# A change to a kernel

A Trainium2 kernel in Tile. Each change is traced through the code before it is run; then its result is given, and at the end why.

## The inputs

From the reference program:

~~~python
D_MODEL = 2048
BATCH = 1
SEQ = 256
DEPTH = 1
MEM_LEN = 256
RMS_EPS = 1e-6
DN_HEAD_DIM = 128
DN_WIDTH = D_MODEL // 2
DN_HEADS = DN_WIDTH // DN_HEAD_DIM
DN_CONV = 4
DN_CHUNK = 64
RW_HEAD_DIM = 64
RW_WIDTH = D_MODEL - DN_WIDTH
RW_HEADS = RW_WIDTH // RW_HEAD_DIM
RW_DECAY_LORA = 64
RW_AAA_LORA = 64
RW_GATE_LORA = 128
RW_GN_EPS = 64e-5
DN_COLS = 4 * DN_WIDTH + 2 * DN_HEADS
RW_COLS = 3 * RW_WIDTH + RW_DECAY_LORA + RW_AAA_LORA + RW_GATE_LORA
IN_COLS = DN_COLS + RW_COLS
XA_HEADS = 4
XA_HEAD_DIM = 128
XA_WIDTH = XA_HEADS * XA_HEAD_DIM
FFN_HIDDEN = 4 * D_MODEL
GROUP_WIDTH = 128
HEAD_DIM = 128
D_GMLP = D_MODEL // 4
D_SB = D_MODEL // 4
D_MIX = D_GMLP + D_SB
N_GMLP_GROUPS = D_GMLP // GROUP_WIDTH
N_SB_HEADS = D_SB // HEAD_DIM
N_MIX_GROUPS = D_MIX // GROUP_WIDTH
D_IN = 2 * D_GMLP + 3 * D_SB
SPLIT_POINTS = (D_GMLP, 2 * D_GMLP, 2 * D_GMLP + D_SB, 2 * D_GMLP + 2 * D_SB)
CHUNK = 128
Q_BLOCK = 128
N_GROUPS = 4
EXPERTS_PER_GROUP = 8
TOP_K = 2
def setup_inputs(seed=0):
    out = dict(first_inputs(seed))
    for name, value in second_inputs(seed + 1).items():
        if name != "x":
            out[name + "_2"] = value
    return out
def setup_inputs(seed=0):
    import zlib
    import numpy as np
    out = dict(_drawn_inputs(seed))
    spreads = {}
    factors = {'dn_norm_w': 4.649,
     'rw_w2': 8.0,
     'rw_a2': 3.218,
     'rw_k_k': 5.137,
     'rw_k_a': 4.595,
     'rw_ln_w': 5.496,
     'rw_ln_b': 6.326,
     'xa_norm_w': 8.0,
     'mem_norm_w': 8.0,
     'ffn_norm_w': 2.835,
     'norm1_g_2': 6.053,
     'gm_norm_g_2': 8.0,
     'gm_bs_2': 4.02,
     'q_norm_g_2': 8.0,
     'k_norm_g_2': 8.0,
     'out_norm_g_2': 5.765,
     'norm2_g_2': 4.299,
     'b_group_2': 8.0,
     'b_route_2': 8.0}
    for name, (base, spread) in spreads.items():
        noise = np.random.default_rng([zlib.crc32(name.encode()), seed]).standard_normal(out[name].shape)
        drawn = base * np.exp(spread * noise) if base else spread * noise
        out[name] = jnp.asarray(drawn.astype(out[name].dtype))
    for name, factor in factors.items():
        out[name] = (out[name] * factor).astype(out[name].dtype)
    return out
~~~

## The kernel

This version passes the check below. Parts that the changes do not touch are left out, as marked.

~~~python
from contextlib import ExitStack
import numpy as np
import concourse.bacc as bacc
import concourse.bass as bass
import concourse.tile as tile
from concourse import bass_utils, mybir
from concourse._compat import with_exitstack
F32 = mybir.dt.float32
F32R = mybir.dt.float32r
I32 = mybir.dt.int32
U32 = mybir.dt.uint32
AF = mybir.ActivationFunctionType
# ... lines 13 to 20 left out
def _units(w, cols=512, kc=4):
# ... lines 22 to 66 left out
    same = half[:, None] == half[None, :]
# ... lines 68 to 93 left out
    add("ebase", row(np.tile([64, 128, 192], 32)))
    CST["second"] = (first, off - first)
    return np.ascontiguousarray(np.concatenate(parts, axis=1))
def pack(i):
# ... lines 98 to 104 left out
    dn = lambda t, h: w[:, t * 1024 + h * 128: t * 1024 + h * 128 + 128]
# ... lines 106 to 109 left out
    cols = []
# ... lines 111 to 133 left out
    gu = np.concatenate([f("w_gate_2")[0], f("w_up_2")[0]], axis=2)
# ... lines 135 to 141 left out
class Prog:
    def __init__(self, ctx, tc, ins, out, dumps=None):
        self.ctx, self.tc, self.nc, self.ins, self.out = ctx, tc, tc.nc, ins, out
        self.dumps = dumps or {}
    def pool(self, name, bufs=1, space=None):
        kw = {"space": space} if space else {}
        return self.ctx.enter_context(self.tc.tile_pool(name=name, bufs=bufs, **kw))
    def c(self, name):
        if name in ("st", "inc"):
            return self.c("scm")[:, 128:192] if name == "st" else self.c("scm")[:, 192:256]
        o, n = CST[name]
        first = CST["second"][0]
        return self.cst2[:, o - first:o - first + n] if o >= first else self.cst[:, o:o + n]
# ... lines 155 to 157 left out
    def dump(self, name, ap):
        if name in self.dumps:
            self.nc.sync.dma_start(self.dumps[name], ap)
# ... lines 161 to 163 left out
        self.rawp = self.pool("raw", 3)
# ... lines 165 to 176 left out
        self.mxp = ctx.enter_context(self.tc.tile_pool(name="mx", bufs=1, space=PSUM))
        self.mxbufs = tags
        self.mxtag = next(iter(tags))
    def mx(self, tag=None):
        tag = tag or self.mxtag
        return self.mxp.tile([128, 512], F32, tag=tag, name="mx", bufs=self.mxbufs[tag])
    def acc(self):
        return self.accp.tile([128, 1024], F32, tag="acc", name="acc")
    def mm(self, out, lhsT, rhs, start=True, stop=True):
        return self.nc.tensor.matmul(out, lhsT=lhsT, rhs=rhs, start=start, stop=stop, skip_group_check=True)
# ... lines 187 to 195 left out
        for _ in range(3):
# ... lines 197 to 204 left out
    def wsplit(self, src, ncol):
        nc = self.nc
        nk = src.shape[1]
        r = self.rawp.tile([128, 2048], F32, tag="raw", name="raw")
        nc.sync.dma_start(r[:, :nk * ncol], src.rearrange("p a c -> p (a c)"))
        kper = 1024 // ncol if 1024 % ncol == 0 else 2
        for j in range(0, nk, kper):
# ... lines 212 to 214 left out
            rs = r[:, j * ncol:j * ncol + n]
# ... lines 216 to 219 left out
    def gemm_To(self, srcs, uh, ul, outs, widths):
        ncol = sum(widths)
        kg = srcs[0].shape[1]
        nk = kg * len(srcs)
        offs = [sum(widths[:j]) for j in range(len(widths))]
        for g, src in enumerate(srcs):
# ... lines 226 to 242 left out
        for g, src in enumerate(srcs):
# ... lines 244 to 261 left out
        for tb in range(2):
# ... lines 263 to 314 left out
        ps = self.mx()
# ... lines 316 to 334 left out
    def rw_small(self, acc):
        nc = self.nc
        P = self.rwp
        raw = P.tile([128, 3, 257], F32, tag="praw", name="praw", bufs=2)
# ... lines 339 to 368 left out
        self.bias = b
    def rw_unit(self, u, praw, oT):
        nc = self.nc
        P = self.rwp
# ... lines 373 to 384 left out
        ps = self.mx()
# ... lines 386 to 395 left out
        nc.scalar.activation(pi, cs, AF.Exp, bias=self.bias[:, 0:1], scale=EXPM05)
        px, pw = pwx[:, :, 0:64], pwx[:, :, 1:65]
        pc = pwx[:, :, 64:65]
        ps = self.mx()
# ... lines 400 to 405 left out
        kk = t1()
        nc.scalar.activation(kk, k, AF.Copy, scale=pc_("k_k"))
        sq = t1()
        nc.scalar.activation(sq, kk, AF.Square)
        ps = self.mx()
# ... lines 411 to 422 left out
        rk = t1()
        nc.vector.scalar_tensor_tensor(rk, r, self.rwc[:, 2, u:u + 1], k2, ALU.mult, ALU.mult)
        ps = self.mx()
# ... lines 426 to 429 left out
        for nm, src, sc in (("vt", v, 1.0), ("ktt", kt, 1.0), ("btt", bb, -1.0)):
# ... lines 431 to 490 left out
        ps = self.mx()
# ... lines 492 to 494 left out
        ps = self.mx()
        self.mm(ps[:, 0:256], self.c("hones"), sq)
        rs = t2()
        nc.scalar.activation(rs, ps[:, 0:256], AF.Ln, bias=self.bias[:, 1:2], scale=1.0 / 64.0)
        nc.scalar.activation(rs, rs, AF.Exp, scale=-0.5)
# ... lines 500 to 502 left out
        ps = self.mx()
        self.mm(ps[:, 0:256], lora[:, 1], self.sg)
        nc.vector.tensor_tensor(oT[:, 8 + u], y, ps[:, 0:256], ALU.mult)
    def dn_gates(self, acc):
        nc = self.nc
        P = self.dnp
        gT = P.tile([16, 256], F32, tag="sqq", name="gT", bufs=1)
        nc.scalar.copy(gT, acc[0:16, 0:256])
        ps = self.mx()
        for tb in range(2):
# ... lines 513 to 516 left out
        G = lambda tag: P.tile([128, 2, 8], F32, tag=tag, name=tag, bufs=1)
# ... lines 518 to 520 left out
        nc.scalar.activation(e, ax, AF.Exp, scale=-1.0)
        nc.scalar.activation(e, e, AF.Ln, bias=self.bias[:, 2:3])
# ... lines 523 to 530 left out
        ps = self.mx()
# ... lines 532 to 570 left out
    def dn_head(self, h, kq, vz, oT):
        nc = self.nc
        P = self.dnp
# ... lines 574 to 590 left out
        nc.scalar.activation(s2, yy, AF.Tanh, scale=0.5)
        nc.vector.scalar_tensor_tensor(s2, s2, 1.0, yy, ALU.add, ALU.mult)
        ps = self.mx()
        for j, src in ((0, 0), (1, 2)):
# ... lines 595 to 600 left out
        for tb in range(2):
# ... lines 602 to 605 left out
        for tb in range(2):
            self.mm(psq[:, tb:tb + 1], sq[:, tb * 128:tb * 128 + 128], self.ones[:, 0:1], start=(tb == 0))
        S = lambda tag: self.smp.tile([128, 2], F32, tag=tag, name=tag)
        xk, ik, rk2, sv, sn, skd = S("xk"), S("ik"), S("rk2"), S("sv"), S("sn"), S("skd")
        nc.vector.tensor_scalar(xk, kss, 4e-6, None, ALU.add)
        rk = self.rsqrt(xk, 2, "d")
# ... lines 612 to 619 left out
        for tb in range(2):
            nc.scalar.activation(vt[:, tb], p4[:, 1, tb], AF.Copy, scale=sv[:, tb:tb + 1])
            nc.vector.tensor_scalar(kd[:, tb], p4[:, 0, tb], skd[:, tb:tb + 1], None, ALU.mult)
        ps = self.mx()
# ... lines 624 to 628 left out
        at = P.tile([128, 2, 64], F32, tag="dat", name="dat")
        for tb in range(2):
# ... lines 631 to 636 left out
        for n in range(4):
# ... lines 638 to 640 left out
            if n:
# ... lines 642 to 647 left out
                nc.scalar.activation(t1[tr_], ps[tr_, 128:256], AF.Copy, scale=self.egc[tr_, tb, h:h + 1])
# ... lines 649 to 658 left out
            if n < 3:
                p2 = self.mx()
                self.mm(p2[:, 0:128], kd[tr_, tb], vn[tr_])
                ns = P.tile([128, 128], F32, tag="dst", name="dst")
                if n:
                    nc.vector.scalar_tensor_tensor(ns, st, self.egl[:, hf, tb, h:h + 1], p2[:, 0:128], ALU.mult, ALU.add)
                else:
                    nc.vector.tensor_copy(ns, p2[:, 0:128])
# ... lines 667 to 669 left out
        for tb in range(2):
            nc.scalar.activation(jk[:, tb], ot[:, tb], AF.Square, accum_out=oss[:, tb:tb + 1])
        fx = S("fx")
        nc.vector.scalar_tensor_tensor(fx, oss, 1.0 / 128.0, qs, ALU.mult, ALU.add)
        fr = self.rsqrt(fx, 2, "e")
        ps = self.mx()
        for tb in range(2):
            nc.scalar.activation(ot[:, tb], ot[:, tb], AF.Copy, scale=fr[:, tb:tb + 1])
            self.tr(ps[:, tb * 128:tb * 128 + 128], ot[:, tb])
        nc.vector.scalar_tensor_tensor(oT[:, h], ps[:, 0:256], self.dnw, zz, ALU.mult, ALU.mult)
    def load_rows(self):
        nc = self.nc
        self.dnrow = self.cp.tile([128, 16], F32, name="dnrow")
        nc.sync.dma_start(self.dnrow, self.ins["dnrow"].partition_broadcast(128).rearrange("p a c -> p (a c)"))
        self.dnw = self.cp.tile([128, 1], F32, name="dnw")
        nc.vector.tensor_scalar(self.dnw, self.p("dn_w"), 0.5, None, ALU.mult)
    def norm_T(self, src, w, uh, ul):
        nc = self.nc
        rs = self.rstd(src)
        for tb in range(2):
            for q in range(2):
                s = slice(q * 1024, q * 1024 + 1024)
                if q:
                    nc.scalar.activation(src[:, tb, s], src[:, tb, s], AF.Copy, scale=rs[:, tb:tb + 1])
                else:
                    nc.vector.tensor_scalar(src[:, tb, s], src[:, tb, s], rs[:, tb:tb + 1], None, ALU.mult)
        self.to_T([src[:, tb] for tb in range(2)], w, uh, ul)
    def mod_init(self):
# ... lines 698 to 700 left out
        nc.sync.dma_start(sc[:, 0], self.ins["c"])
        nc.scalar.activation(sc[:, 1], sc[:, 0], AF.Tanh, scale=0.5)
# ... lines 703 to 705 left out
    def mod_half(self, j):
# ... lines 707 to 709 left out
        nc.sync.dma_start(a[0:2], self.ins["bmod"][j])
        for k in range(16):
            w = self.modp.tile([128, 1024], F32, tag="mraw", name="mraw")
            nc.sync.dma_start(w, self.ins["wmod"][j, k])
            nc.vector.scalar_tensor_tensor(a, w, self.silc[:, k:k + 1], a, ALU.mult, ALU.add)
        for g in range(2):
# ... lines 716 to 719 left out
            nc.vector.tensor_reduce(self.modc[:, j // 2, o:o + 4], ps.rearrange("p (c x) -> p c x", c=4),
                                    mybir.AxisListType.X, ALU.add)
    def row_bcast(self, col, dst):
        nc = self.nc
        for g in range(4):
            ps = self.mx()
            for c in range(4):
                k = g * 4 + c
                self.mm(ps[:, c * 128:c * 128 + 128], col[:, k:k + 1].to_broadcast([128, 128]), self.ident, start=(c == 0))
            nc.vector.tensor_copy(dst[:, g * 512:g * 512 + 512], ps)
    def phase1(self):
        self.bp = self.pool("b16", 3)
        with ExitStack() as ctx:
            self.psum(ctx, 0, {"acc": 2, "rwa": 2, "rwb": 2, "dn": 2})
            self.smp = ctx.enter_context(self.tc.tile_pool(name="small1", bufs=3))
            self.rwp = ctx.enter_context(self.tc.tile_pool(name="rwp", bufs=1))
            self.dnp = ctx.enter_context(self.tc.tile_pool(name="dnp", bufs=2))
            return self.mixers()
    def mixers(self):
        nc = self.nc
        b16 = self.b16
        xt = b16()
        for tb in range(2):
            for q in range(2):
                nc.sync.dma_start(xt[:, tb, q * 1024:q * 1024 + 1024], self.ins["x"][tb * 128:tb * 128 + 128, q * 1024:q * 1024 + 1024])
# ... lines 745 to 747 left out
        uh, ul = r16(b16(F32R)), r16(b16(F32R))
        self.norm_T(xt, lambda c: self.p("mix_w", c), uh, ul)
        oT = r16(b16())
        acc, acg = self.mx("acc"), self.mx("dn")
        self.gemm_To([self.ins["win_s"][g] for g in range(4)], uh, ul, [acc[:, 0:256], acc[:, 256:512], acg[:16, 0:256]],
                     (128, 128, 16))
        self.mxtag = "dn"
        self.rw_small(acc)
        self.dn_gates(acg)
        rw, cur = [], None
        gemm = lambda q: self.gemm_T2([self.ins["win"][q, g] for g in range(2)], uh, ul)
        for u in range(8):
            while len(rw) < 3 * u + 3:
                acc = gemm(len(rw) // 2)
                for b in range(2):
# ... lines 763 to 765 left out
                    nc.scalar.copy(praw[:, len(rw) % 3, 1:257], acc[:, b * 256:b * 256 + 256])
                    rw.append(praw)
# ... lines 768 to 771 left out
    def b16(self, dt=F32):
        return self.bp.tile([128, 2, D], dt, tag="b16", name="b16")
    def cols(self, q):
        return slice(q * 512, q * 512 + 512)
    def final_piece(self, q):
        nc = self.nc
        for tb in range(2):
            hs = self.h[:, tb, self.cols(q)]
            nc.scalar.activation(self.mx(), hs, AF.Square, accum_out=self.ss1[:, tb, q:q + 1])
            nc.vector.tensor_tensor(hs, hs, self.wf[:, self.cols(q)], ALU.mult)
            nc.scalar.activation(self.mx(), hs, AF.Square, accum_out=self.ss2[:, tb, q:q + 1])
    def final_init(self):
        self.wf = self.row_slot()
        self.nc.sync.dma_start(self.wf, self.ins["wf"].partition_broadcast(128).rearrange("p a c -> p (a c)"))
        self.ss1 = self.smp.tile([128, 2, 4], F32, tag="ss1", name="ss1", bufs=1)
        self.ss2 = self.smp.tile([128, 2, 4], F32, tag="ss2", name="ss2", bufs=1)
    def add_h(self, acc, q, scale=None):
        nc = self.nc
        for tb in range(2):
            hs = self.h[:, tb, self.cols(q)]
            if scale is None:
                nc.vector.tensor_tensor(hs, acc[:, tb * 512:tb * 512 + 512], hs, ALU.add)
            else:
                nc.vector.scalar_tensor_tensor(hs, acc[:, tb * 512:tb * 512 + 512], scale[:, tb:tb + 1], hs, ALU.mult, ALU.add)
    def mem_kv(self):
# ... lines 797 to 804 left out
        for tb in range(2):
            t = self.rawp.tile([128, 2048], F32, tag="raw", name="raw")
            nc.sync.dma_start(t, self.ins["mem"][tb * 128:tb * 128 + 128])
            mt.append(t)
            self.sumsq(t, ss[:, tb])
        rs = self.rstd_from(ss)
        for tb in range(2):
            nc.scalar.activation(mt[tb], mt[tb], AF.Copy, scale=rs[:, tb:tb + 1])
        mh, ml = r16(self.b16(F32R)), r16(self.b16(F32R))
        self.to_T(mt, lambda c: self.p("mem_w", c), mh, ml)
        for j in range(2):
            acc = self.gemm_T2([self.ins["wk"][j, g] for g in range(2)], mh, ml)
            nc.scalar.copy(self.kT[:, 2 * j:2 * j + 2], acc.rearrange("p (h t) -> p h t", h=2))
        accs = [self.mx(), self.mx()]
        self.gemm_No([self.ins["wv"][g] for g in range(4)], mh, ml, accs)
        for tb in range(2):
            nc.scalar.copy(self.vm[:, tb], accs[tb])
    def xattn(self):
        nc = self.nc
        r16 = lambda a: a.rearrange("p b (k t) -> p (b k) t", t=256)
        with ExitStack() as ctx:
            P = ctx.enter_context(self.tc.tile_pool(name="xa", bufs=2))
            uh, ul = r16(self.b16(F32R)), r16(self.b16(F32R))
            self.to_T([self.h[:, 0], self.h[:, 1]], lambda c: self.p("xa_w", c), uh, ul)
            rs = self.rstd(self.h)
            sc = self.smp.tile([128, 2], F32, tag="xsc", name="xsc")
            nc.vector.tensor_scalar(sc, rs, 128.0 ** -0.5, None, ALU.mult)
            nsc = self.smp.tile([128, 2], F32, tag="xnsc", name="xnsc")
            nc.vector.tensor_scalar(nsc, sc, -1.0, None, ALU.mult)
            acc = self.gemm_T([self.ins["wq"][g] for g in range(4)], uh, ul)
            qT = P.tile([128, 4, 256], F32, tag="qT", name="qT", bufs=1)
            nc.scalar.copy(qT, acc.rearrange("p (h t) -> p h t", h=4))
            xh = P.tile([128, 4, 256], F32R, tag="xh", name="xh", bufs=1)
            xl = P.tile([128, 4, 256], F32R, tag="xl", name="xl", bufs=1)
            for h in range(4):
# ... lines 840 to 842 left out
                S = lambda tag: self.smp.tile([128, 2], F32, tag=tag, name=tag)
                mxv, nb, sm, ri = S("xmx"), S("xnb"), S("xsm"), S("xri")
                nc.vector.tensor_reduce(mxv, ps.rearrange("p (b m) -> p b m", b=2), mybir.AxisListType.X, ALU.max)
                nc.vector.tensor_tensor(nb, mxv, nsc, ALU.mult)
                pr = P.tile([128, 2, 256], F32, tag="pr", name="pr")
                for tb in range(2):
                    nc.scalar.activation(pr[:, tb], ps[:, tb * 256:tb * 256 + 256], AF.Exp, bias=nb[:, tb:tb + 1],
                                         scale=sc[:, tb:tb + 1], accum_out=sm[:, tb:tb + 1])
                nc.vector.reciprocal(ri, sm)
                for tb in range(2):
                    nc.vector.tensor_scalar(pr[:, tb], pr[:, tb], ri[:, tb:tb + 1], None, ALU.mult)
                ps = self.mx()
                for mb in range(2):
                    for tb in range(2):
                        self.tr(ps[:, mb * 256 + tb * 128:mb * 256 + tb * 128 + 128], pr[:, tb, mb * 128:mb * 128 + 128])
# ... lines 858 to 862 left out
                self.hilo(ps[:, 0:256], xh[:, h], xl[:, h])
            for q in range(4):
                acc = self.gemm_N([self.ins["wo"][q, 0]], xh, xl)
                self.add_h(acc, q)
    def ffn(self, extra):
        nc = self.nc
        r16 = lambda a: a.rearrange("p b (k t) -> p (b k) t", t=256)
        with ExitStack() as ctx:
            P = ctx.enter_context(self.tc.tile_pool(name="ffn", bufs=2))
            uh, ul = r16(self.b16(F32R)), r16(self.b16(F32R))
            self.to_T([self.h[:, 0], self.h[:, 1]], lambda c: self.p("ffn_w", c), uh, ul)
            rs = self.rstd(self.h)
            r2 = self.smp.tile([128, 2], F32, tag="r2", name="r2")
            nc.vector.tensor_tensor(r2, rs, rs, ALU.mult)
            def first(g):
                xh = P.tile([128, 8, 256], F32R, tag="fh", name="fh")
                xl = P.tile([128, 8, 256], F32R, tag="fl", name="fl")
                for j in range(2):
                    acc = self.gemm_T([self.ins["w1"][g * 2 + j, k] for k in range(4)], uh, ul)
                    for b in range(2):
# ... lines 883 to 888 left out
                        nc.scalar.copy(xh[:, s], y)
                        nc.vector.tensor_tensor(xl[:, s], y, xh[:, s], ALU.subtract)
                return xh, xl
            def second(g, xh, xl):
                for q in range(4):
                    acc = self.gemm_N([self.ins["w2"][q, g * 2 + k] for k in range(2)], xh, xl)
# ... lines 895 to 898 left out
            cur = first(0)
            for g in range(8):
                nxt = first(g + 1) if g < 7 else None
                for _ in range(2):
                    if extra:
                        extra.pop(0)()
                second(g, *cur)
                cur = nxt
    def later(self):
        self.psum(self.ctx, 2, {"mx": 2, "mg": 1, "lg": 1})
# ... lines 909 to 911 left out
    def phase2(self, oT):
# ... lines 913 to 915 left out
        for tb in range(2):
            nc.sync.dma_start(self.h[:, tb], self.ins["x"][tb * 128:tb * 128 + 128])
        oh, ol = r16(self.b16(F32R)), r16(self.b16(F32R))
        for g in range(8):
            s = slice(g * 2, g * 2 + 2)
            self.hilo(oT[:, s], oh[:, s], ol[:, s])
        for q in range(4):
            acc = self.gemm_N([self.ins["wout"][q, g] for g in range(4)], oh, ol)
            self.add_h(acc, q)
        self.dump("h1", self.h)
        self.xattn()
        self.dump("h2", self.h)
        self.mod_init()
        with ExitStack() as ctx:
            self.modp = ctx.enter_context(self.tc.tile_pool(name="modp", bufs=2))
            self.ffn([lambda j=j: self.mod_half(j) for j in range(12)])
        self.dump("h3", self.h)
        self.dump("modc", self.modc)
    def to_T_ab(self, xn, a, b, uh, ul, pool):
        nc = self.nc
        for c in range(16):
# ... lines 937 to 941 left out
            nc.scalar.copy(uh[:, c, :], f)
            nc.vector.tensor_tensor(ul[:, c, :], f, uh[:, c, :], ALU.subtract)
    def rms_T(self, x, pool):
# ... lines 945 to 948 left out
        for j in range(2):
# ... lines 950 to 952 left out
            nc.scalar.activation(r[:, s], ps, AF.Ln, scale=1.0 / 128.0, bias=self.eps)
        nc.scalar.activation(r, r, AF.Exp, scale=-0.5)
# ... lines 955 to 957 left out
    def ab(self, scale, g, name):
        a = self.smp.tile([128, 16], F32, tag=name, name=name, bufs=1)
        self.nc.vector.scalar_tensor_tensor(a, scale, 1.0, g, ALU.add, ALU.mult)
        return a
    def c2(self):
# ... lines 963 to 966 left out
        nc.sync.dma_start(self.cst2, self.ins["cst"][:, first:first + n])
        self.eps = self.c2p.tile([128, 1], F32, name="eps")
        nc.vector.memset(self.eps, 1e-6)
    def block2(self):
# ... lines 971 to 974 left out
        with ExitStack() as ctx:
            P = ctx.enter_context(self.tc.tile_pool(name="b2", bufs=1))
            gmw = P.tile([128, 4, 128], F32, name="gmw")
            nc.sync.dma_start(gmw, self.ins["gmw"])
            gmb = P.tile([128, 4, 128], F32, name="gmb")
            nc.sync.dma_start(gmb.rearrange("p g t -> p (g t)"), self.ins["gmb"].partition_broadcast(128).rearrange("p a c -> p (a c)"))
            nc.gpsimd.tensor_tensor(gmw, gmw, self.c("le").unsqueeze(1).to_broadcast([128, 4, 128]), ALU.mult)
            X = mybir.AxisListType.X
            rf = self.rstd_from(self.ss1)
            s = self.smp.tile([128, 2], F32, tag="s2", name="s2")
            nc.vector.tensor_reduce(s, self.ss2, X, ALU.add)
# ... lines 986 to 992 left out
            xn = self.b16()
            for q in range(4):
                c = self.cols(q)
                nc.scalar.activation(xn[:, 0, c], h[:, 0, c], AF.Copy, scale=rr[:, 0:1])
                nc.vector.tensor_scalar(xn[:, 1, c], h[:, 1, c], rr[:, 1:2], None, ALU.mult)
            uh, ul = r16(self.b16(F32R)), r16(self.b16(F32R))
            self.to_T_ab(xn, self.ab(self.modc[:, 1], self.p("n1_g"), "A1"), self.modc[:, 0], uh, ul, P)
            for tb in range(2):
                nc.scalar.activation(h[:, tb], h[:, tb], AF.Copy, scale=rf[:, tb:tb + 1])
            self.dump("x2", h)
            g1 = self.row_slot()
            self.row_bcast(self.modc[:, 2], g1)
            w = lambda q: [self.ins["win2"][q, g] for g in range(4)]
# ... lines 1006 to 1015 left out
            def product(j, yh, yl):
                for q in range(4):
                    acc = self.gemm_N([self.ins["wout2"][q, j]], yh, yl)
                    for tb in range(2):
                        t = P.tile([128, 512], F32, tag="xg", name="xg", bufs=2)
                        nc.vector.tensor_tensor(t, acc[:, tb * 512:tb * 512 + 512], g1[:, self.cols(q)], ALU.mult)
                        hs = h[:, tb, self.cols(q)]
# ... lines 1023 to 1029 left out
            for j, (name, gcol) in enumerate((("qn", qs), ("kn", self.p("kg")))):
# ... lines 1031 to 1036 left out
                qk.append(t)
# ... lines 1038 to 1040 left out
            nc.scalar.copy(vb, acc.rearrange("p (b x) -> p b x", b=2))
# ... lines 1042 to 1045 left out
            ltm = self.c("lt").unsqueeze(1).unsqueeze(1).to_broadcast([128, 4, 2, 128])
            dg = lambda a: a.rearrange("p h (c t) -> p h c t", c=3)[:, :, 0:3:2]
            for hd in range(4):
# ... lines 1049 to 1051 left out
                nc.scalar.copy(z[:, hd], ps[:, 0:384])
            nc.vector.scalar_tensor_tensor(fl(e), fl(z), -1.0, fl(z), ALU.mult, ALU.max)
            nc.scalar.activation(fl(e), fl(e), AF.Exp, scale=-1.0)
            nc.scalar.activation(fl(e), fl(e), AF.Ln, bias=self.bias[:, 2:3])
            nc.vector.scalar_tensor_tensor(fl(nl), fl(z), 0.0, fl(e), ALU.max, ALU.add)
            nc.vector.tensor_tensor(dg(nl), dg(nl), ltm, ALU.mult)
            nc.vector.scalar_tensor_tensor(fl(z), fl(z), 0.0, fl(e), ALU.min, ALU.subtract)
            for hd in range(4):
# ... lines 1060 to 1064 left out
                nc.vector.tensor_tensor(z[:, hd], z[:, hd], ps[:, 0:384], ALU.subtract)
            nc.scalar.activation(fl(z), fl(z), AF.Exp)
            nc.vector.tensor_tensor(dg(z), dg(z), ltm, ALU.mult)
            for hd in range(4):
# ... lines 1069 to 1071 left out
                nc.scalar.copy(yb[:, hd], ps[:, 0:256])
            yb = finish(1, yb, ("qn", "kn"))
            self.mxtag = "mg"
# ... lines 1075 to 1085 left out
            nc.vector.tensor_reduce(vs, sq, X, ALU.add)
            nc.vector.tensor_scalar(vs, vs, 1.0 / 128.0, 1e-6, ALU.mult, ALU.add)
            vr = self.rsqrt(vs, 8)
            nc.vector.tensor_tensor(va, va, vr.unsqueeze(2).to_broadcast([128, 8, 128]), ALU.mult)
            for g in range(4):
                ps = self.mx()
                for tb in range(2):
                    self.mm(ps[:, tb * 128:tb * 128 + 128], va[:, tb * 4 + g], gmw[:, g], start=(tb == 0))
                t = P.tile([128, 2, 128], F32, tag="gt", name="gt", bufs=2)
                nc.vector.scalar_tensor_tensor(t, ps[:, 0:256].rearrange("p (b x) -> p b x", b=2), self.p("gng", g),
                                               gmb[:, g].unsqueeze(1).to_broadcast([128, 2, 128]), ALU.mult, ALU.add)
# ... lines 1097 to 1104 stand in the diff
        self.A2 = self.ab(self.modc[:, 4], self.p("n2_g"), "A2")
        self.B2 = self.modc[:, 3]
        wr = R.tile([128, 16, 36], F32, name="wr")
        nc.sync.dma_start(wr, self.ins["wgr"])
        self.wrh = R.tile([128, 16, 36], F32R, name="wrh")
        self.wrl = R.tile([128, 16, 36], F32R, name="wrl")
        self.hilo(wr, self.wrh, self.wrl)
        br = R.tile([128, 36], F32, name="br")
        nc.sync.dma_start(br, self.ins["bgr"].partition_broadcast(128).rearrange("p a c -> p (a c)"))
        ps = self.mx()
        for c in range(16):
            self.mm(ps[:, 0:36], self.B2[:, c:c + 1].to_broadcast([128, 128]), wr[:, c], start=(c == 0), stop=(c == 15))
        self.crow = self.smp.tile([128, 36], F32, tag="crow", name="crow", bufs=1)
        nc.vector.tensor_tensor(self.crow, ps[:, 0:36], br, ALU.add)
        self.ss1 = self.smp.tile([128, 2, 4], F32, tag="ss1", name="ss1", bufs=1)
        self.lg = self.mx("lg")
        self.rp = R
    def route_piece(self, q):
# ... lines 1123 to 1129 stand in the diff
            fl = self.rp.tile([128, 256], F32R, tag="hml", name="hml", bufs=2)
            nc.scalar.activation(fh, ps[:, :256], AF.Copy, scale=self.A2[:, c:c + 1])
            nc.vector.scalar_tensor_tensor(fl, ps[:, :256], self.A2[:, c:c + 1], fh, ALU.mult, ALU.subtract)
            for i, (a, b) in enumerate(((self.wrh, fh), (self.wrh, fl), (self.wrl, fh))):
                self.mm(self.lg[0:36, 0:256], a[:, c], b, start=(c == 0 and i == 0), stop=(c == 15 and i == 2))
        for tb in range(2):
            nc.scalar.activation(self.mx(), h[:, tb, self.cols(q)], AF.Square, accum_out=self.ss1[:, tb, q:q + 1])
        if q == 3:
# ... lines 1138 to 1142 left out
            self.rs = self.rstd_from(self.ss1)
            self.L = self.smp.tile([128, 2, 36], F32, tag="L", name="L", bufs=1)
            for tb in range(2):
                nc.vector.scalar_tensor_tensor(self.L[:, tb], ps[:, tb * 36:tb * 36 + 36], self.rs[:, tb:tb + 1], self.crow,
                                               ALU.mult, ALU.add)
    def route(self, P):
        nc = self.nc
        h = self.h
        X = mybir.AxisListType.X
# ... lines 1152 to 1158 stand in the diff
            G, E = L[:, :, 0:4], L[:, :, 4:36].rearrange("p b (g e) -> p b g e", g=4)
            desc = self.c("desc")
            def first_max(v, n, name):
                m, q, mq, oh = t(name + "m", 2), t(name + "q", 2, n), t(name + "x", 2), t(name + "o", 2, n)
                nc.vector.tensor_reduce(m, v, X, ALU.max)
                nc.vector.tensor_tensor(q, v, e2(m, n), ALU.is_equal)
                nc.vector.tensor_tensor(q, q, b2(desc[:, 8 - n:8], n), ALU.mult)
                nc.vector.tensor_reduce(mq, q, X, ALU.max)
                nc.vector.tensor_tensor(oh, q, e2(mq, n), ALU.is_equal)
                return m, oh
            mg, og = first_max(G, 4, "g")
            pg = t("pg", 2)
            ex = t("ex", 2, 4)
            nc.vector.tensor_tensor(ex, G, e2(mg, 4), ALU.subtract)
            nc.scalar.activation(ex, ex, AF.Exp)
            nc.vector.tensor_reduce(pg, ex, X, ALU.add)
            nc.vector.reciprocal(pg, pg)
            ogb = og.unsqueeze(3).to_broadcast([128, 2, 4, 8])
# ... lines 1177 to 1179 left out
            for tb in range(2):
                nc.vector.tensor_reduce(es[:, tb], em[:, tb].rearrange("p g e -> p e g"), X, ALU.add)
# ... lines 1182 to 1186 left out
            nc.vector.tensor_tensor(w2, m2, m1, ALU.subtract)
# ... lines 1188 to 1197 left out
            S = t("S", 2, 4, 8)
            self.W = P.tile([128, 2, 32], F32, name="W")
            W4 = self.W.rearrange("p b (g e) -> p b g e", g=4)
            gb = lambda a: a.unsqueeze(2).to_broadcast([128, 2, 4, 8])
            nc.vector.tensor_tensor(S, ogb, gb(s8), ALU.mult)
            nc.vector.tensor_tensor(W4, ogb, gb(v8), ALU.mult)
            S2 = S.rearrange("p b g e -> p b (g e)")
            ps = self.mx()
            self.mm(ps[:, 0:64], self.c("lt"), S2.rearrange("p b e -> p (b e)"))
            self.mm(ps[:, 32:64], self.ones, S2[:, 0], start=False)
            for tb in range(2):
                self.mm(ps[:, 64:96], self.ones, S2[:, tb], start=False)
# ... lines 1210 to 1256 stand in the diff
                for tb in range(2):
                    for a in (self.xh, self.xl):
                        self.mm(ps[:, kk * 256:kk * 256 + n], a[:, tb, k * 128:k * 128 + 128], oh[:, tb], start=first)
# ... lines 1260 to 1291 stand in the diff
        nc.vector.scalar_tensor_tensor(th[:n], th[:n], 1.0, ps[:n, 0:256], ALU.add, ALU.mult)
        a = P.tile([128, 256], F32, tag="ea", name="ea", bufs=2)
        nc.vector.scalar_tensor_tensor(a[:n], th[:n], sw[:n], ps[:n, 256:512], ALU.mult, ALU.mult)
        p3 = self.mx()
        for fc in range(2):
# ... lines 1297 to 1316 stand in the diff
                c = (half * 2 + q) * 512
                qs = slice(q * 512, q * 512 + 512)
                y = P.tile([128, 512], F32, tag="ey", name="ey", bufs=2)
                nc.vector.tensor_tensor(y[:n], acc[:n, qs], self.g2row[:n, c:c + 512], ALU.mult)
                nc.scalar.copy(yh[:n, qs], y[:n])
                nc.vector.tensor_tensor(yl[:n, qs], y[:n], yh[:n, qs], ALU.subtract)
                for tb in range(2):
# ... lines 1324 to 1327 left out
                    nc.vector.tensor_tensor(hs, hs, p4, ALU.add)
    def onehot(self, P, quad):
        oh = P.tile([128, 2, 256], F32R, tag="oh", name="oh", bufs=2)
        for tb in range(2):
            self.nc.vector.tensor_tensor(
                oh[:, tb].rearrange("p (e j) -> p e j", j=64),
# ... lines 1334 to 1394 stand in the diff
        self.phase2(oT)
        self.block2()
        self.moe()
        for tb in range(2):
            for q in range(4):
                self.nc.sync.dma_start(self.out[tb * 128:tb * 128 + 128, self.cols(q)], self.h[:, tb, self.cols(q)])
@with_exitstack
def block_pair_kernel(ctx: ExitStack, tc: tile.TileContext, out, ins):
    Prog(ctx, tc, ins, out).run()
def kernel(**inputs):
    arrays = pack(inputs)
    nc = bacc.Bacc("TRN2", target_bir_lowering=False, num_devices=1)
    ins = {k: nc.dram_tensor(k, v.shape, mybir.dt.from_np(v.dtype), kind="ExternalInput").ap() for k, v in arrays.items()}
    out = nc.dram_tensor("out", (T, D), F32, kind="ExternalOutput").ap()
    with tile.TileContext(nc) as tc:
        block_pair_kernel(tc, out, ins)
    r = bass_utils.run_bass_kernel_spmd(nc, [arrays], core_ids=[0])
    return r.results[0]["out"].reshape(1, T, D)
~~~

## The check

Each version is built for the chip and then run in the instruction-level simulator with its race detector on. The run must end, and the outputs must be finite and agree with the reference within bounds. A version can fail by a data race, a semaphore race, a deadlock, NaN or inf, wrong values, a read of memory that it has not written, or a refusal by the build. The simulator fills memory that was never written with NaN and refuses most reads of bytes that still belong to an earlier tile. Tile gives a tile its slot at its first write; tiles of one tag take their slots in the order in which the code first writes them, while other ready work may be reordered; a deadlock over slots is found when the kernel is built. The race detector takes semaphore waits and drains, with what follows from them, as order. Queue order serves between TensorE's matmuls and transposes, except in the row-tile case below; on another engine it does not order a compute instruction's write after an earlier compute instruction's read, whatever the distance. It also counts as data races, when nothing orders them, two engines on one PSUM bank and 32-partition quadrant, reads included; two matmuls from different row tiles of one tiling mode into one bank and quadrant; and two Pool instructions in which different Q7 cores both read or both write the same 16 partitions, the cores being counted from each operand's start partition. A wait on an engine's compute instruction covers its earlier compute instructions. Most reads of SBUF or PSUM bytes last written under another tensor's name are refused, padding included.

## Change 1, to the kernel above

~~~diff
--- before.py
+++ after.py
@@ -1097,8 +1097,11 @@
                 nc.vector.tensor_tensor(ya[:, g], t.rearrange("p b x -> p (b x)"), ua[:, g], ALU.mult)
             self.log_exp_tables()
             ya = finish(0, ya, ("yh", "yl"))
+            self.weights_init()
+            self.load_ahead(2)
             self.route_init(P)
             product(0, *ya)
+            self.load_ahead(5)
             self.dump("x3", h)
     def route_init(self, R):
         nc = self.nc
@@ -1123,7 +1126,7 @@
         nc = self.nc
         h = self.h
         for c in range(4 * q, 4 * q + 4):
-            ps = self.mx()
+            ps = self.mx("mx" if c % 3 else "mg")
             for tb in range(2):
                 self.tr(ps[:, tb * 128:tb * 128 + 128], h[:, tb, c * 128:c * 128 + 128])
             fh = self.rp.tile([128, 256], F32R, tag="hmh", name="hmh", bufs=2)
@@ -1152,7 +1155,6 @@
         with ExitStack() as ctx:
             R = ctx.enter_context(self.tc.tile_pool(name="route", bufs=1))
             t = lambda name, *shape: R.tile([128] + list(shape), F32, tag=name, name=name)
-            xh, xl = self.b16(F32R), self.b16(F32R)
             b2 = lambda a, n: a.unsqueeze(1).to_broadcast([128, 2, n])
             e2 = lambda a, n: a.unsqueeze(2).to_broadcast([128, 2, n])
             L = self.L
@@ -1210,47 +1212,35 @@
             self.rm = P.tile([128, 2, 32], F32, name="rm")
             nc.vector.scalar_tensor_tensor(self.rm, ps[:, 0:64].rearrange("p (b e) -> p b e", b=2), 1.0, S2, ALU.add, ALU.mult)
             nc.vector.tensor_scalar(self.rm, self.rm, -1.0, None, ALU.add)
-            for q in range(4):
-                for tb in range(2):
-                    c = self.cols(q)
-                    nc.scalar.activation(xh[:, tb, c], h[:, tb, c], AF.Copy, scale=self.rs[:, tb:tb + 1])
-                    nc.vector.scalar_tensor_tensor(xl[:, tb, c], h[:, tb, c], self.rs[:, tb:tb + 1], xh[:, tb, c],
-                                                   ALU.mult, ALU.subtract)
-            cnt = t("cnt", 32)
-            nc.vector.tensor_copy(cnt, ps[:, 64:96])
-            has = t("has", 96)
-            nc.vector.tensor_tensor(has.rearrange("p (e b) -> p e b", b=3), cnt.unsqueeze(2).to_broadcast([128, 32, 3]),
-                                    self.c("ethr").unsqueeze(1).to_broadcast([128, 32, 3]), ALU.is_gt)
-            cur = has
-            for k in range(7):
-                d = 1 << k
-                nx = t(f"cum{k % 2}", 96)
-                nc.vector.tensor_copy(nx[:, 0:d], cur[:, 0:d])
-                nc.vector.tensor_tensor(nx[:, d:96], cur[:, d:96], cur[:, 0:96 - d], ALU.add)
-                cur = nx
-            self.nov = P.tile([128, 1], I32, name="nov")
-            nc.vector.tensor_copy(self.nov, cur[:, 95:96])
-            pos = t("pos", 96)
-            nc.vector.tensor_tensor(pos, cur, has, ALU.subtract)
-            hit = t("hit", 8, 96)
-            bx = lambda a: a.unsqueeze(1).to_broadcast([128, 8, 96])
-            nc.vector.tensor_tensor(hit, bx(pos), self.c("iota")[:, 0:8].unsqueeze(2).to_broadcast([128, 8, 96]), ALU.is_equal)
-            nc.vector.tensor_tensor(hit, hit, bx(has), ALU.mult)
-            self.otab = P.tile([128, 2, 8], F32, name="otab")
-            hv = t("hv", 8, 96)
-            for j, nm in enumerate(("eidx", "ebase")):
-                nc.vector.tensor_tensor(hv, hit, bx(self.c(nm)), ALU.mult)
-                nc.vector.tensor_reduce(self.otab[:, j], hv, X, ALU.add)
-            self.ojt = P.tile([128, 1], F32, name="ojt")
-            nc.vector.memset(self.ojt, 0.0)
-        self.xh, self.xl = xh, xl
-        self.dump("W", self.W)
-        self.dump("otab", self.otab)
+            self.cnt = P.tile([128, 32], F32, name="cnt")
+            nc.vector.tensor_copy(self.cnt, ps[:, 64:96])
+    def overflow_table(self, P, S):
+        nc = self.nc
+        t = lambda name: P.tile([128, 96], F32, tag=name, name=name)
+        has = t("has")
+        nc.vector.tensor_tensor(has.rearrange("p (e b) -> p e b", b=3), self.cnt.unsqueeze(2).to_broadcast([128, 32, 3]),
+                                self.c("ethr").unsqueeze(1).to_broadcast([128, 32, 3]), ALU.is_gt)
+        cur = has
+        for k in range(7):
+            d = 1 << k
+            nx = S.tile([128, 96], F32, tag="eth", name="cum", bufs=2)
+            nc.vector.tensor_copy(nx[:, 0:d], cur[:, 0:d])
+            nc.vector.tensor_tensor(nx[:, d:96], cur[:, d:96], cur[:, 0:96 - d], ALU.add)
+            cur = nx
+        pos = t("pos")
+        nc.vector.tensor_tensor(pos, cur, has, ALU.subtract)
+        nm1 = P.tile([128, 1], F32, name="nm1")
+        nc.vector.tensor_scalar(nm1, cur[:, 95:96], -1.0, 0.0, ALU.add, ALU.max)
+        self.nov = P.tile([128, 1], I32, name="nov")
+        nc.vector.tensor_copy(self.nov, nm1)
+        self.ojt = P.tile([128, 1], F32, name="ojt")
+        nc.vector.memset(self.ojt, 0.0)
+        self.ohas, self.opos = has, pos
     def gather(self, P, oh, n):
         nc = self.nc
-        xs = self.b16().rearrange("p b (k t) -> p (b k) t", t=256)
+        out = [[P.tile([128, 8, 128], F32, tag="xs", name="xs", bufs=6) for _ in range(2)] for _ in range((n + 127) // 128)]
         for j in range(8):
-            ps = self.mx()
+            ps = self.mx("mx" if j % 3 else "mg")
             for kk in range(2):
                 k = j * 2 + kk
                 first = kk == 0
@@ -1260,32 +1250,30 @@
                         first = False
             for kk in range(2):
                 k = j * 2 + kk
-                nc.scalar.activation(xs[:, k, 0:n], ps[:, kk * 256:kk * 256 + n], AF.Identity,
-                                     scale=self.A2[:, k:k + 1], bias=self.B2[:, k:k + 1])
-        return xs
-    def experts(self, P, srcs, xs, o, oh, wt, ring):
-        nc = self.nc
-        n = 64 * len(srcs)
+                for p, o in enumerate(out):
+                    w = min(n, 128)
+                    nc.scalar.activation(o[k // 8][:, k % 8, 0:w], ps[:, kk * 256 + p * 128:kk * 256 + p * 128 + w], AF.Identity,
+                                         scale=self.A2[:, k:k + 1], bias=self.B2[:, k:k + 1])
+        return out
+    def experts(self, P, ne, gu, dn, xs, oh, wt):
+        nc = self.nc
+        n = 64 * ne
         ps = self.mx()
         for kg in range(4):
-            ws = []
-            for gu, _ in srcs:
-                w = ring()
-                nc.sync.dma_start(w, gu(kg).rearrange("p a c -> p (a c)"))
-                ws.append(w)
+            ws = gu(kg)
             for kk in range(4):
                 for e, w in enumerate(ws):
-                    self.mm(ps[64 * e:64 * e + 64], xs[:, kg * 4 + kk, o + 64 * e:o + 64 * e + 64], w[:, kk * 512:kk * 512 + 512],
+                    self.mm(ps[64 * e:64 * e + 64], xs[kg // 2][:, kg % 2 * 4 + kk, 64 * e:64 * e + 64], w[:, kk * 512:kk * 512 + 512],
                             start=(kg == 0 and kk == 0), stop=(kg == 3 and kk == 3))
         ot = P.tile([128, 256], F32R, tag="oht", name="oht", bufs=2)
         p2 = self.mx()
         for tb in range(2):
             self.tr(p2[:n, tb * 128:tb * 128 + 128], oh[:, tb].bitcast(F32))
         for tb in range(2):
-            self.mm(p2[:n, 256:256 + len(srcs)], oh[:, tb].bitcast(F32), wt(tb), start=False)
+            self.mm(p2[:n, 256:256 + ne], oh[:, tb].bitcast(F32), wt(tb), start=False)
         nc.scalar.copy(ot[:n], p2[:n, 0:256])
         sw = self.smp.tile([128, 1], F32, tag="slw", name="slw")
-        for e in range(len(srcs)):
+        for e in range(ne):
             nc.vector.tensor_scalar(sw[64 * e:64 * e + 64], p2[64 * e:64 * e + 64, 256 + e:257 + e], 0.5, None, ALU.mult)
         th = P.tile([128, 256], F32, tag="eth", name="eth", bufs=2)
         nc.scalar.activation(th[:n], ps[:n, 0:256], AF.Tanh, scale=0.5)
@@ -1297,20 +1285,15 @@
             self.tr(p3[:, fc * 128:fc * 128 + n], a[:n, fc * 128:fc * 128 + 128])
         at = P.tile([128, 2, 128], F32, tag="eat", name="eat", bufs=2)
         nc.vector.tensor_copy(at[:, :, :n], p3[:, 0:256].rearrange("p (f s) -> p f s", f=2)[:, :, :n])
-        wd = []
-        for fc in range(2):
-            for _, dn in srcs:
-                w = ring()
-                nc.sync.dma_start(w, dn(fc))
-                wd.append(w)
+        wd = dn()
         for half in range(2):
             acc = self.acc()
             for fc in range(2):
                 for q in range(2):
                     c = (half * 2 + q) * 512
-                    for e in range(len(srcs)):
+                    for e in range(ne):
                         self.mm(acc[64 * e:64 * e + 64, q * 512:q * 512 + 512], at[:, fc, 64 * e:64 * e + 64],
-                                wd[fc * len(srcs) + e][:, c:c + 512], start=(fc == 0), stop=(fc == 1))
+                                wd[fc * ne + e][:, c:c + 512], start=(fc == 0), stop=(fc == 1))
             yh = self.hlp.tile([128, 1024], F32R, tag="wh", name="yh")
             yl = self.hlp.tile([128, 1024], F32R, tag="wl", name="yl")
             for q in range(2):
@@ -1334,61 +1317,116 @@
                 self.rm[:, tb, quad * 4:quad * 4 + 4].unsqueeze(2).to_broadcast([128, 4, 64]),
                 self.c("iota").unsqueeze(1).to_broadcast([128, 4, 64]), ALU.is_equal)
         return oh
+    def rows_hilo(self, P):
+        nc = self.nc
+        self.xh, self.xl = self.b16(F32R), self.b16(F32R)
+        for q in range(4):
+            for tb in range(2):
+                c = self.cols(q)
+                f = P.tile([128, 512], F32, tag="ey", name="xf", bufs=2)
+                nc.scalar.activation(f, self.h[:, tb, c], AF.Copy, scale=self.rs[:, tb:tb + 1])
+                nc.scalar.copy(self.xh[:, tb, c], f)
+                nc.gpsimd.tensor_tensor(self.xl[:, tb, c], f, self.xh[:, tb, c], ALU.subtract)
+    def weights_init(self):
+        self.loads = []
+        for p in range(16):
+            for kg in range(4):
+                for e in (2 * p, 2 * p + 1):
+                    self.loads.append(self.ins["wgu"][e, kg].rearrange("p a c -> p (a c)"))
+            for fc in range(2):
+                for e in (2 * p, 2 * p + 1):
+                    self.loads.append(self.ins["wd"][e, fc])
+        self.loaded = []
+        self.slot = self.used = 0
+    def slot_tile(self, P):
+        k = self.slot % 9
+        self.slot += 1
+        if k < 2:
+            if k == 0:
+                self.pair = self.b16()
+            return self.pair[:, k]
+        if k < 5:
+            return self.rawp.tile([128, 2048], F32, tag="raw", name="raw")
+        return P.tile([128, 2048], F32, tag="mw", name="mw", bufs=4)
+    def load_ahead(self, n, P=None):
+        while len(self.loaded) < min(n, len(self.loads)):
+            j = len(self.loaded)
+            if j - 9 + (j % 9 == 0) >= self.used:
+                break
+            w = self.slot_tile(P)
+            self.nc.sync.dma_start(w, self.loads[j])
+            self.loaded.append(w)
+    def take(self, n, P):
+        self.load_ahead(len(self.loads), P)
+        self.used += n
+        return self.loaded[self.used - n:self.used]
     def moe(self):
         nc = self.nc
         with ExitStack() as ctx:
             self.mxtag = "mx"
+            K = ctx.enter_context(self.tc.tile_pool(name="kept", bufs=1))
+            self.route(K)
+            P = ctx.enter_context(self.tc.tile_pool(name="moe", bufs=1))
+            self.load_ahead(9, P)
+            self.rows_hilo(P)
+            oh = self.onehot(P, 0)
+            xs = self.gather(P, oh, 256)
             self.g2row = self.row_slot()
             self.row_bcast(self.modc[:, 5], self.g2row)
-            self.route(ctx.enter_context(self.tc.tile_pool(name="kept", bufs=1)))
-            P = ctx.enter_context(self.tc.tile_pool(name="moe", bufs=1))
-            state = [0]
-            def ring():
-                state[0] += 1
-                if state[0] % 10 < 3:
-                    return self.rawp.tile([128, 2048], F32, tag="raw", name="raw")
-                return P.tile([128, 2048], F32, tag="mw", name="mw", bufs=7)
-            self.overflow(P, ring)
-            src = lambda e: (lambda kg: self.ins["wgu"][e, kg], lambda fc: self.ins["wd"][e, fc])
+            gu = lambda kg: self.take(2, P)
+            dn = lambda: self.take(4, P)
             for quad in range(8):
-                oh = self.onehot(P, quad)
-                xs = self.gather(P, oh, 256)
                 for pr in range(2):
                     p = quad * 2 + pr
-                    self.experts(P, [src(2 * p), src(2 * p + 1)], xs, pr * 128, oh[:, :, pr * 128:pr * 128 + 128],
-                                 lambda tb: self.W[:, tb, 2 * p:2 * p + 2], ring)
-    def overflow(self, P, ring):
+                    if pr and quad < 7:
+                        oh2 = self.onehot(P, quad + 1)
+                        xs2 = self.gather(P, oh2, 256)
+                    self.experts(P, 2, gu, dn, xs[pr], oh[:, :, pr * 128:pr * 128 + 128],
+                                 lambda tb: self.W[:, tb, 2 * p:2 * p + 2])
+                oh, xs = oh2, xs2
+            self.overflow_table(K, P)
+            self.extra(P)
+            n = nc.values_load(self.nov[0:1, 0:1], min_val=0, max_val=7)
+            with self.tc.For_i(0, n, 1):
+                self.extra(P)
+    def extra(self, P):
         nc = self.nc
         X = mybir.AxisListType.X
-        n = nc.values_load(self.nov[0:1, 0:1], min_val=0, max_val=8)
-        with self.tc.For_i(0, n, 1) as i:
-            t = lambda name, *shape: P.tile([128] + list(shape), F32, tag=name, name=name)
-            sel = t("osel", 8)
-            nc.vector.tensor_tensor(sel, self.c("iota")[:, 0:8], self.ojt.to_broadcast([128, 8]), ALU.is_equal)
-            nc.vector.tensor_scalar(self.ojt, self.ojt, 1.0, None, ALU.add)
-            v = t("oval", 2, 8)
-            nc.vector.tensor_tensor(v, self.otab, sel.unsqueeze(1).to_broadcast([128, 2, 8]), ALU.mult)
-            eb = t("oeb", 2)
-            nc.vector.tensor_reduce(eb, v, X, ALU.add)
-            ei = P.tile([128, 1], I32, name="oei")
-            nc.vector.tensor_copy(ei, eb[:, 0:1])
-            oe = t("ooe", 32)
-            nc.vector.tensor_tensor(oe, self.c("iota")[:, 0:32], eb[:, 0:1].to_broadcast([128, 32]), ALU.is_equal)
-            pick = t("opick", 2, 32)
-            oeb = oe.unsqueeze(1).to_broadcast([128, 2, 32])
-            rk, wk = t("ork", 2), t("owk", 2)
-            for a, r in ((self.rm, rk), (self.W, wk)):
-                nc.vector.tensor_tensor(pick, a, oeb, ALU.mult)
-                nc.vector.tensor_reduce(r, pick, X, ALU.add)
-            nc.vector.tensor_tensor(rk, rk, eb[:, 1:2].to_broadcast([128, 2]), ALU.subtract)
-            oh = P.tile([128, 2, 64], F32R, name="ooh")
-            nc.vector.tensor_tensor(oh, self.c("iota").unsqueeze(1).to_broadcast([128, 2, 64]),
-                                    rk.unsqueeze(2).to_broadcast([128, 2, 64]), ALU.is_equal)
-            xs = self.gather(P, oh, 64)
-            e = nc.values_load(ei[0:1, 0:1], engines=(mybir.EngineType.SP,), min_val=0, max_val=31)
-            gu = lambda kg: self.ins["wgu"][bass.ds(e, 1), kg].rearrange("o p a c -> (o p) a c")
-            dn = lambda fc: self.ins["wd"][bass.ds(e, 1), fc].rearrange("o p c -> (o p) c")
-            self.experts(P, [(gu, dn)], xs, 0, oh, lambda tb: wk[:, tb:tb + 1], ring)
+        t = lambda name, *shape: P.tile([128] + list(shape), F32, tag=name, name=name)
+        hit, eb = t("ohit", 96), t("oeb", 2)
+        hv = P.tile([128, 2, 96], F32, tag="eth", name="ohv", bufs=2)
+        live1 = t("olive1", 1)
+        nc.vector.scalar_tensor_tensor(hit, self.opos, self.ojt, self.ohas, ALU.is_equal, ALU.mult)
+        nc.vector.tensor_scalar(self.ojt, self.ojt, 1.0, None, ALU.add)
+        for j, nm in enumerate(("eidx", "ebase")):
+            nc.vector.tensor_tensor(hv[:, j], hit, self.c(nm), ALU.mult)
+        nc.vector.tensor_reduce(eb, hv, X, ALU.add)
+        nc.vector.tensor_reduce(live1, hit, X, ALU.add)
+        ei = P.tile([128, 1], I32, name="oei")
+        nc.vector.tensor_copy(ei, eb[:, 0:1])
+        oe = t("ooe", 32)
+        nc.vector.tensor_tensor(oe, self.c("iota")[:, 0:32], eb[:, 0:1].to_broadcast([128, 32]), ALU.is_equal)
+        pick = t("opick", 2, 32)
+        oeb = oe.unsqueeze(1).to_broadcast([128, 2, 32])
+        rk, wk = t("ork", 2), t("owk", 2)
+        for a, r in ((self.rm, rk), (self.W, wk)):
+            nc.vector.tensor_tensor(pick, a, oeb, ALU.mult)
+            nc.vector.tensor_reduce(r, pick, X, ALU.add)
+        nc.vector.tensor_tensor(rk, rk, eb[:, 1:2].to_broadcast([128, 2]), ALU.subtract)
+        nc.vector.tensor_scalar(rk, rk, 1.0, live1, ALU.add, ALU.mult)
+        nc.vector.tensor_scalar(rk, rk, -1.0, None, ALU.add)
+        oh = P.tile([128, 2, 64], F32R, name="ooh")
+        nc.vector.tensor_tensor(oh, self.c("iota").unsqueeze(1).to_broadcast([128, 2, 64]),
+                                rk.unsqueeze(2).to_broadcast([128, 2, 64]), ALU.is_equal)
+        xs = self.gather(P, oh, 64)
+        e = nc.values_load(ei[0:1, 0:1], engines=(mybir.EngineType.SP,), min_val=0, max_val=31)
+        def load(src):
+            w = self.slot_tile(P)
+            nc.sync.dma_start(w, src)
+            return w
+        gu = lambda kg: [load(self.ins["wgu"][bass.ds(e, 1), kg].rearrange("o p a c -> (o p) (a c)"))]
+        dn = lambda: [load(self.ins["wd"][bass.ds(e, 1), fc].rearrange("o p c -> (o p) c")) for fc in range(2)]
+        self.experts(P, 1, gu, dn, xs[0], oh, lambda tb: wk[:, tb:tb + 1])
     def run(self):
         self.setup()
         oT = self.phase1()
~~~

### Trace

1. The hunks in order.
 - Block2 tail: `weights_init`, `load_ahead(2)` and `load_ahead(5)`, using tags b16 and raw.
 - `route_piece`: PSUM tag mg or mx by c % 3.
 - `route`: xh/xl and the overflow tables leave; `self.cnt` [128,32] stays in pool kept.
 - `overflow_table`: has and pos in kept, cum under tag eth.
 - `gather`: xs becomes [128,8,128] tiles, bufs=6, with PSUM mg/mx.
 - `experts`: takes ne, gu, dn and xs halves.
 - `rows_hilo`: tag ey, with a GpSimd subtract.
 - `slot_tile`, `load_ahead`, `take`: a ring of nine weight slots.
 - `moe`: gather one quad ahead, one static `extra`, then a loop of nov trips.
 - `extra`: a hit row, `live1`, and `slot_tile` loads.

2. Early loads. With used = 0, j = 0 gives 0-9+1 = -8, so it loads. k = 0 opens `self.pair = self.b16()` and k = 1 takes its second half. j = 2,3,4 give k = 2,3,4, all raw, so `P=None` is never dereferenced. Do the raw tiles starve `wsplit`? `load_ahead(5)` stands after `product(0, *ya)`, and no printed gemm call follows it before the experts. xn, uh and ul have their printed uses before this point, and the later requests, apart from the ring's own new pairs, are xh and xl, since gather no longer takes b16. That makes pair + xh + xl = 3.

3. Ring reuse. `load_ahead(9, P)` adds j = 5..8 with k = 5..8, four mw tiles against bufs=4. At the first `take(2)`, j = 9 gives 1 >= 0 and breaks; used becomes 2 and loads 0,1 are returned. At the second take, j = 9 gives 1 >= 2, false, so a new pair opens. Both halves of the old pair were read by kg = 0 matmuls already written in code. j = 10 loads and j = 11 breaks at 2 >= 2. In general load j needs j-9 consumed, and a pair opener needs j-8 consumed too. Does `dn` ever lack four loaded tiles? At used = 8 the previous `take` ran with used = 6 and got through j = 14; the present one runs with 8 and reaches j = 16, so loads 8..11 exist. The last trip stops at 192 = 16 × 12. No load waits on a reader that comes later in code.

4. Load order. Per p: kg 0..3 with e, e+1, then fc 0 and fc 1 with both e. `gu` returns two for one kg, and `wd[fc * ne + e]` matches [fc0e0, fc0e1, fc1e0, fc1e1]. Each target is [128,2048] F32, as before.

5. The xs tiles. k = kg*4+kk; k // 8 = kg // 2 and k % 8 = kg % 2 * 4 + kk. At k = 11 (kg 2, kk 3) both give tile 1, column 3. For n = 256, p = 0 covers PSUM columns 0..127 of the kk half and p = 1 covers 128..255, each w = 128. For n = 64 there is one p, w = 64, and the expert reads columns 0..63 only. Do six slots suffice? Quad 0 takes four. At pr = 1 the next gather needs four: two are free and two come back from `experts` with `xs[0]`, already in code. Live are xs[1] plus four, exactly six. Every later quad repeats this. oh has bufs=2, with oh and oh2 live together; quad 2's one-hot waits for quad 0's last reader, which precedes it. At quad 7 `oh, xs = oh2, xs2` rebinds existing names.

6. PSUM tags. mg has one buffer. In `gather` j = 0,3,6 use mg and the rest use mx. Each tile is filled by TensorE, then read by two or four ScalarE activations, and then is free. In `experts`, ps and p2 may hold both mx slots; p3 comes after ps is read by Tanh and the multiplies. The next gather is traced outside that span, so neither tag has a holder waiting for a later tile. Cross-engine access to a bank follows the tile dependences. In `route_piece` the tile is likewise read by fh and fl and dropped; lg is its own tag.

7. `rows_hilo`: f is written in full by ScalarE, xh is its rounded copy, and xl is f minus xh on GpSimd. The Trainium skill says GPSIMD cannot touch PSUM; all three operands are SBUF. Each Q7 core stays on its own partitions, since all operands start at partition 0. h is read before any expert adds to it, so the value is the old one. F32R as a GpSimd output is new among the printed lines, and the Trainium skill does not state an objection to it.

8. `overflow_table`. cum under eth, bufs=2: trip k = 0 reads has and writes c0; k = 1 reads c0 and writes c1; k = 2 needs c0's slot, last read at k = 1. The last trip has d = 64, and 0:64 plus 64:96 fill all 96 columns. eth's tile is 1024 bytes, while cum is 384 and hv 768, each fully written before it is read. nm1 = max(total-1, 0). With 512 assignments, at most 7 overflow blocks can arise, so max_val 7 holds.

9. `extra`. hit = (pos == ojt) * has selects one block, since pos is the exclusive count. For no overflow, hit is 0, live1 is 0, ei is 0, and rk = (rk-base+1)*0-1 = -1, which no iota entry equals. The one-hot is then zero, so the gathered rows become the bias B2 and the scatter adds zero. With overflow, live1 = 1 leaves rk unchanged. ojt goes 0, 1, ..., so one static call plus total-1 trips covers every block. `live1` and `ojt` are [128,1] F32 pointer scalars in SBUF, starting in the same quadrant as the tensors.

10. Slots in `extra`. After 192 loads slot % 9 = 3: the static call uses k = 3..8 (two raw, four mw). The traced loop body begins at 198 % 9 = 0, so it opens its own pair, then k = 1, three raw and one mw. The pair is thus opened in the body that reads it. b16 holds xh, xl and this pair.

11. Space and lifetimes. mw drops 3 × 8192 = 24576 bytes, and xs adds 6 × 4096 = 24576. The small rows (cnt 128, has 384, pos 384, ohit 384, a few scalars, less osel, oval and otab) add a little over 1 KiB; the absolute total cannot be formed from the printed lines. g2row is filled after the first gather but before `experts` reads it. `row_slot` is left out. cnt is copied from the counting matmul's PSUM before that tile goes.

12. Weighing. No step yields a certain fault. The riskiest new access is the b16 pair reused for load 9, closed by `if j - 9 + (j % 9 == 0) >= self.used`, which puts both halves' readers first. Residual risk is SBUF space, the hidden `row_slot`, and the GpSimd F32R write. The forecast is that the version passes.

Verdict before the run: it passes the check (chance of passing: 80 in 100).

### Result

The version passed the check.

## Why change 1 passed

A near version deadlocked:

~~~text
DeadlockException: Deadlock detected!
Tile oh_20785 (needed by I-20786, InstTensorTensor from kernel.py::1315) is waiting for a slot of tag 'oh' (without tag= or offset=, a tile's tag is its name) of pool 'moe' (bufs=2); all of that tag's slots are held by oh_20141, oh_20399.
Tile xs_20448 (needed by I-20458, InstActivation from kernel.py::1255) is waiting for a slot of tag 'xs' (without tag= or offset=, a tile's tag is its name) of pool 'moe' (bufs=6); all of that tag's slots are held by xs_20144, xs_20167, xs_20190, xs_20213, xs_20402, xs_20425.
[cut]
~~~

From that version to this one (the hunks that bear on the fault; one other is left out):

~~~diff
--- before.py
+++ after.py
@@ -1239,8 +1239,6 @@
     def gather(self, P, oh, n):
         nc = self.nc
-        out = []
+        out = [[P.tile([128, 8, 128], F32, tag="xs", name="xs", bufs=6) for _ in range(2)] for _ in range((n + 127) // 128)]
         for j in range(8):
-            if j % 2 == 0:
-                out.append(P.tile([128, 4, 256], F32, tag="xs", name="xs", bufs=6))
             ps = self.mx("mx" if j % 3 else "mg")
             for kk in range(2):
@@ -1253,8 +1251,10 @@
             for kk in range(2):
                 k = j * 2 + kk
-                nc.scalar.activation(out[-1][:, k % 4, 0:n], ps[:, kk * 256:kk * 256 + n], AF.Identity,
-                                     scale=self.A2[:, k:k + 1], bias=self.B2[:, k:k + 1])
+                for p, o in enumerate(out):
+                    w = min(n, 128)
+                    nc.scalar.activation(o[k // 8][:, k % 8, 0:w], ps[:, kk * 256 + p * 128:kk * 256 + p * 128 + w], AF.Identity,
+                                         scale=self.A2[:, k:k + 1], bias=self.B2[:, k:k + 1])
         return out
-    def experts(self, P, ne, gu, dn, xs, o, oh, wt):
+    def experts(self, P, ne, gu, dn, xs, oh, wt):
         nc = self.nc
         n = 64 * ne
@@ -1264,5 +1264,5 @@
             for kk in range(4):
                 for e, w in enumerate(ws):
-                    self.mm(ps[64 * e:64 * e + 64], xs[kg][:, kk, o + 64 * e:o + 64 * e + 64], w[:, kk * 512:kk * 512 + 512],
+                    self.mm(ps[64 * e:64 * e + 64], xs[kg // 2][:, kg % 2 * 4 + kk, 64 * e:64 * e + 64], w[:, kk * 512:kk * 512 + 512],
                             start=(kg == 0 and kk == 0), stop=(kg == 3 and kk == 3))
         ot = P.tile([128, 256], F32R, tag="oht", name="oht", bufs=2)
@@ -1382,5 +1382,5 @@
                         oh2 = self.onehot(P, quad + 1)
                         xs2 = self.gather(P, oh2, 256)
-                    self.experts(P, 2, gu, dn, xs, pr * 128, oh[:, :, pr * 128:pr * 128 + 128],
+                    self.experts(P, 2, gu, dn, xs[pr], oh[:, :, pr * 128:pr * 128 + 128],
                                  lambda tb: self.W[:, tb, 2 * p:2 * p + 2])
                 oh, xs = oh2, xs2
~~~

The tightest place is tag `xs`, with `bufs=6`. At `pr` = 1, `xs2 = self.gather(P, oh2, 256)` needs four tiles while quad 0's four were all written.

The passing code cuts by expert pair. `o[k // 8][:, k % 8, 0:w]` puts columns 0 to 127 in `xs[0]` and the rest in `xs[1]`, and `self.experts(P, 2, gu, dn, xs[pr], ...)` reads one pair only. When the second gather is written, the `pr` = 0 call already holds every reader of `xs[0]`. Two slots are free and two come back: 2 of quad 0 plus 4 of quad 1 make 6.

The near version cut by k, in tiles `[128, 4, 256]`, and each `experts` call read all four through `xs[kg]`. Its `pr` = 1 call, written after the gather, still needed all four, so the demand was 4 + 4 = 8. The message agrees: `xs_20448` waits while six are held, likely four of quad 0 and `xs_20402`, `xs_20425` of quad 1. The waiting `oh_20785` is likely quad 2's one-hot, stuck behind the same stall.

The rule, from the task's account of Tile and the message, is that slots are given at first write, in code order within a tag, and return only after the tile's last access.

The trace in hindsight. The forecast was right. Step 5 decided it: it counted `xs[1]` plus four as "exactly six", and placed the last readers of `xs[0]` before the next gather. The recount agrees. Step 3's ring bounds (j = 14 with used = 6, j = 16 with used = 8), step 10's 192 % 9 = 3 and 198 % 9 = 0, and step 11's 24576 bytes each way also agree. 

Steps 2, 6 and 11 leaned partly on left-out lines: the last uses of `uh` and `ul` before the early loads, part of the body of `product`, the PSUM tile `p4`, and `row_slot` with the space total. The pass settles the space doubt and, for the build and simulator, the F32R output on GpSimd. A chip run is not run.

To carry over. When a gather is moved ahead of the last consumer of the previous group, and that consumer cannot be reordered ahead of it (here both take `mx` tiles, whose slots go in code order), count the slots of the gather's own tag at its first writes: tiles that a later-written call still reads plus the new ones must fit `bufs`. Check which axis the tiles are cut along, since that decides whether an earlier call frees any.
